# A change to a kernel

A Trainium2 kernel in Tile. Each change is traced through the code before it is run; then its result is given, and at the end why.

## The inputs

From the reference program:

~~~python
D_MODEL = 1024
BATCH = 1
SEQ = 512
DEPTH = 1
GLA_HEADS = 4
GLA_DK = 64
GLA_DV = 128
GLA_LOWRANK = 16
GLA_TAU = 16.0
GLA_CHUNK = 64
MOBA_HEADS = 8
MOBA_DH = 64
MOBA_BLOCK = 256
MOBA_TOPK = 3
MOBA_QCHUNK = 128
REL_BUCKETS = 32
REL_MAX_DIST = 128
MEM_LEN = 256
MEM_HEADS = 4
MEM_DH = 128
N_GROUPS = 4
EXPERTS_PER_GROUP = 8
N_EXPERTS = N_GROUPS * EXPERTS_PER_GROUP
TOPK_IN_GROUP = 2
D_EXPERT = 512
MOE_BLOCK = 128
EPS = 1e-6
GLA_QK = GLA_HEADS * GLA_DK
GLA_V = GLA_HEADS * GLA_DV
MOBA_W = MOBA_HEADS * MOBA_DH
MEM_W = MEM_HEADS * MEM_DH
IN_SPLITS = (GLA_QK, GLA_QK, GLA_V, GLA_V, GLA_LOWRANK, MOBA_W, MOBA_W, MOBA_W, D_MODEL, D_MODEL)
D_IN = sum(IN_SPLITS)
SPLIT_POINTS = tuple(sum(IN_SPLITS[:i + 1]) for i in range(len(IN_SPLITS) - 1))
kernel_name = 'hybrid_gla_moba_hmoe_block'
_drawn_inputs = setup_inputs
def setup_inputs(seed: int = 0) -> dict:
    key = jax.random.key(seed)
    ks = jax.random.split(key, 26)
    f32 = jnp.float32
    L = DEPTH
    def nrm(k, shape, scale):
        return jax.random.normal(k, shape, f32) * scale
    def gain(k, shape):
        return 1.0 + 0.02 * jax.random.normal(k, shape, f32)
    return {
        'x': nrm(ks[0], (BATCH, SEQ, D_MODEL), 1.0),
        'mem': nrm(ks[1], (BATCH, MEM_LEN, D_MODEL), 1.0),
        'g_mem': gain(ks[2], (D_MODEL,)),
        'rel_bias': nrm(ks[3], (REL_BUCKETS, MOBA_HEADS), 0.5),
        'g_mix': gain(ks[4], (L, D_MODEL)),
        'w_in': nrm(ks[5], (L, D_MODEL, D_IN), D_MODEL ** -0.5),
        'w_alpha_up': nrm(ks[6], (L, GLA_LOWRANK, GLA_QK), GLA_LOWRANK ** -0.5),
        'b_alpha': nrm(ks[7], (L, GLA_QK), 0.1),
        'g_gla_head': gain(ks[8], (L, GLA_HEADS, GLA_DV)),
        'w_proj_gla': nrm(ks[9], (L, GLA_V, D_MODEL), GLA_V ** -0.5),
        'w_proj_moba': nrm(ks[10], (L, MOBA_W, D_MODEL), MOBA_W ** -0.5),
        'w_out': nrm(ks[11], (L, D_MODEL, D_MODEL), D_MODEL ** -0.5),
        'g_cross': gain(ks[12], (L, D_MODEL)),
        'w_cq': nrm(ks[13], (L, D_MODEL, MEM_W), D_MODEL ** -0.5),
        'w_ckv': nrm(ks[14], (L, D_MODEL, 2 * MEM_W), D_MODEL ** -0.5),
        'w_co': nrm(ks[15], (L, MEM_W, D_MODEL), MEM_W ** -0.5),
        'g_moe': gain(ks[16], (L, D_MODEL)),
        'w_router_group': nrm(ks[17], (L, D_MODEL, N_GROUPS), D_MODEL ** -0.5),
        'b_router_group': nrm(ks[18], (L, N_GROUPS), 0.01),
        'w_router_expert': nrm(ks[19], (L, D_MODEL, N_EXPERTS), D_MODEL ** -0.5),
        'b_router_expert': nrm(ks[20], (L, N_EXPERTS), 0.01),
        'w_exp_gate': nrm(ks[21], (L, N_EXPERTS, D_MODEL, D_EXPERT), D_MODEL ** -0.5),
        'w_exp_up': nrm(ks[22], (L, N_EXPERTS, D_MODEL, D_EXPERT), D_MODEL ** -0.5),
        'w_exp_down': nrm(ks[23], (L, N_EXPERTS, D_EXPERT, D_MODEL), D_EXPERT ** -0.5),
        'g_final': gain(ks[24], (D_MODEL,)),
    }
def setup_inputs(seed=0):
    import zlib
    import numpy as np
    out = dict(_drawn_inputs(seed))
    spreads = {}
    factors = {'g_mem': 6.391,
     'g_gla_head': 3.826,
     'g_cross': 8.0,
     'b_router_group': 22.688,
     'b_router_expert': 26.8,
     'g_final': 8.145,
     'g_moe': 8.0}
    for name, (base, spread) in spreads.items():
        noise = np.random.default_rng([zlib.crc32(name.encode()), seed]).standard_normal(out[name].shape)
        drawn = base * np.exp(spread * noise) if base else spread * noise
        out[name] = __import__('jax').numpy.asarray(drawn.astype(out[name].dtype))
    for name, factor in factors.items():
        out[name] = (out[name] * factor).astype(out[name].dtype)
    return out
~~~

## The kernel

This version passes the check below. Parts that the changes do not touch are left out, as marked.

~~~python
import math
from contextlib import ExitStack
from itertools import islice
import numpy as np
import concourse.bass as bass
import concourse.tile as tile
from concourse import mybir
from concourse._compat import with_exitstack
F32 = mybir.dt.float32
F32R = mybir.dt.float32r
BF16 = mybir.dt.bfloat16
I16 = mybir.dt.int16
I32 = mybir.dt.int32
U8 = mybir.dt.uint8
U32 = mybir.dt.uint32
AF = mybir.ActivationFunctionType
ALU = mybir.AluOpType
AX = mybir.AxisListType
P = 128
T = 512
NT = T // P
D = 1024
KD = D // P
NE = 32
CAP = 64
ESTR = 512
NX = (2 * T) // CAP
MASKED = -1.0e30
LOWEST = -3.0e38
EPS = 1e-6
def _t5_buckets():
    n = np.arange(256)
    nf = np.maximum(n, 1).astype(np.float32)
    large = 16 + (np.log(nf / np.float32(16)) / np.float32(math.log(8.0)) * np.float32(16)).astype(np.int32)
    large = np.minimum(large, 31)
    return np.where(n < 16, n, large)
def _shape_constants():
# ... lines 38 to 42 left out
    row = np.concatenate([jcode, e512, np.arange(NE, dtype=np.float32), np.arange(NX, dtype=np.float32)])
    keep = np.concatenate(
        [np.eye(P, dtype=np.float32), np.tile(row, (P, 1)), (ESTR * (p // CAP) + p % CAP).astype(np.float32)[:, None]], axis=1
# ... lines 46 to 53 left out
C_KEEP, C_EARLY = _shape_constants()
def bcast_rows(ap, n):
    return bass.AP(tensor=ap.tensor, offset=ap.offset, ap=[[0, P], [1, n]])
@with_exitstack
def block_kernel(ctx, tc, x, mem, g_mem, rel_bias, g_mix, w_in, w_alpha_up, b_alpha, g_gla_head, w_proj_gla,
# ... lines 59 to 62 left out
    V, S, G, PE, SY = nc.vector, nc.scalar, nc.gpsimd, nc.tensor, nc.sync
# ... lines 64 to 67 left out
    cp = ctx.enter_context(tc.tile_pool(name="cp", bufs=1))
    bp = ctx.enter_context(tc.tile_pool(name="bp", bufs=NB))
    mp = ctx.enter_context(tc.tile_pool(name="mp", bufs=MB))
    sp = ctx.enter_context(tc.tile_pool(name="sp", bufs=4))
    pp = ctx.enter_context(tc.tile_pool(name="pp", bufs=8, space=bass.MemoryType.PSUM))
    dp = ctx.enter_context(tc.tile_pool(name="dp", bufs=1, space=bass.MemoryType.DRAM))
    ctx.enter_context(tc.manual_schedule(engines=MANUAL))
    def blk(name, shape, dt=F32):
        return bp.tile([P] + list(shape), dt, tag="b", name=name)
    def med(name, shape, dt=F32, parts=P):
        return mp.tile([parts] + list(shape), dt, tag="m", name=name)
    def small(name, shape, dt=F32):
        few = math.prod(shape) <= 8
        return sp.tile([P] + list(shape), dt, tag="few" if few else f"s_{name}", name=name, bufs=NS if few else 1)
    def ps(name, shape, parts=P):
        return pp.tile([parts] + list(shape), F32, tag="p", name=name)
    def cut(b):
        at = [0]
        def take(shape, dt=F32):
            size = math.prod(shape) * mybir.dt.size(dt) // 4
            o, at[0] = at[0], at[0] + size
            ap = b[:, o:at[0]]
            if dt != F32:
                ap = ap.bitcast(dt)
            return ap.rearrange("p (a b) -> p a b", b=shape[-1]) if len(shape) > 1 else ap
        return take
    def rows2(name, n, w=T, dt=F32):
        per = 1024 // w
        b = [blk(f"{name}{i}", [per, w], dt) for i in range(-(-n // per))]
        return [b[k // per][:, k % per, :] for k in range(n)]
    def hilo(name, n=KD, w=T):
        return rows2(name + "h", n, w, F32R), rows2(name + "l", n, w, F32R)
    def f(ap):
        return ap.bitcast(F32)
    def mm3(o, lh, ll, rh, rl, first, last):
        PE.matmul(o, lh, rh, start=first, stop=False)
        PE.matmul(o, lh, rl, start=False, stop=False)
        PE.matmul(o, ll, rh, start=False, stop=last)
    def mm(o, l, r, first=True, last=True, **kw):
        PE.matmul(o, l, r, start=first, stop=last, **kw)
    def tcol(t):
        return slice(t * P, (t + 1) * P)
    marks = set()
    def weave(main, fill):
        for req in main:
            if isinstance(req, str):
                while req not in marks:
                    next(fill)
            else:
                while req > 0:
                    step = next(fill, None)
                    if step is None:
                        break
                    req -= step
    def drain(*gens):
        for g in gens:
            for _ in g:
                pass
    def steps(g, n):
        for _ in range(n):
            next(g, None)
    plan, loaded, ready, used = [], [], [], [0]
    def wview(w):
        return w.rearrange("(k p) n -> p k n", p=P)
    def add_feat(w, c0, nt):
        for i in range(nt):
            plan.append((wview(w)[:, :, c0 + i * P:c0 + (i + 1) * P], KD, P))
    def add_rows(w, c0, n, kparts=(4, 4)):
        kk = 0
        for kn in kparts:
            plan.append((wview(w)[:, kk:kk + kn, c0:c0 + n], kn, n))
            kk += kn
# ... lines 140 to 160 left out
    def split(hi, lo, src, eng=V):
        S.activation(hi, src, AF.Copy)
        eng.tensor_tensor(lo, src, f(hi), op=ALU.subtract)
    def wload(n):
        while len(loaded) < min(n, len(plan)):
            src, k, w = plan[len(loaded)]
            raw = blk("wraw", [k, w])
            SY.dma_start(raw, src)
            loaded.append(raw)
    def wsplit(n, eng=V):
        wload(n)
        while len(ready) < min(n, len(plan)):
            _, k, w = plan[len(ready)]
            hi, lo = blk("whi", [k, w], F32R), blk("wlo", [k, w], F32R)
            split(hi, lo, loaded[len(ready)], eng)
            ready.append((hi, lo))
    def wnext(k, n):
        i = used[0]
        assert plan[i][1:] == (k, n), (i, plan[i][1:], k, n)
        used[0] += 1
        wload(i + 1 + AHEAD)
        wsplit(i + 1 + SAHEAD)
        return ready[i]
    keep = cp.tile([P, C_KEEP.shape[1]], F32, name="keep")
    x_in = [blk(f"xi{t}", [D]) for t in range(NT)]
    g_row = bp.tile([1, D], F32, tag="b", name="g_row")
# ... lines 187 to 196 left out
    ident = keep[:, 0:128]
# ... lines 198 to 211 left out
    neghalf = cp.tile([P, 4], F32, name="neghalf")
    ones_c = cp.tile([P, 1], BF16, name="ones_c")
# ... lines 214 to 220 left out
    gmask = first([4, P], U8)
    def keep_warm(n):
        o = ps("warm", [P])
        for _ in range(n):
            mm(o, ones_b, ones_b)
# ... lines 226 to 246 left out
    def norm_rows(rows, gain):
        return scaled_rows(rows, rms_scale(rows), gain)
    def scaled_rows(rows, r, gain):
        xr = blk("xr", [D])
        V.scalar_tensor_tensor(xr, rows, r, gain, op0=ALU.mult, op1=ALU.mult)
        return xr
    class Feat:
        def __init__(self, name, n=KD, w=T):
            self.per = 1024 // w
            self.hb = [blk(f"{name}h{i}", [self.per, w], F32R) for i in range(n // self.per)]
            self.lb = [blk(f"{name}l{i}", [self.per, w], F32R) for i in range(n // self.per)]
            self.hi = [self.hb[k // self.per][:, k % self.per, :] for k in range(n)]
            self.lo = [self.lb[k // self.per][:, k % self.per, :] for k in range(n)]
        def put(self, k0, cols, src):
            parts = [((k0 + j) // self.per, src[:, j:j + self.per, :]) for j in range(0, src.shape[1], self.per)]
            for b, part in parts:
                S.activation(self.hb[b][:, :, cols], part, AF.Copy)
            for b, part in parts:
                V.tensor_tensor(self.lb[b][:, :, cols], part, f(self.hb[b][:, :, cols]), op=ALU.subtract)
    def to_feat(xr, dst, t, between=lambda: None):
        for h in range(2):
            if h:
                between()
            t_ps = ps("tps", [4, P])
            for j in range(4):
                PE.transpose(t_ps[:, j, :], xr[:, (4 * h + j) * P:(4 * h + j + 1) * P], ident)
            dst.put(4 * h, tcol(t), t_ps)
    def feat(o, wh, wl, xh, xl, us=0.65):
        nk = len(xh)
        for k in range(nk):
            mm3(o, wh[:, k, :], wl[:, k, :], xh[k], xl[k], k == 0, k == nk - 1)
            yield us
    def in_feat(n, evac, src, mark=None, w=T):
        for i in range(n):
            wh, wl = wnext(KD, P)
            o = ps("fo", [w])
            yield from feat(o, wh, wl, src.hi, src.lo, 0.65 * w / T)
            evac(i, o)
        marks.add(mark)
# ... lines 286 to 300 left out
    rg, vg, qk = rows2("rg", NT), rows2("vg", NT), rows2("qk", 4)
# ... lines 302 to 305 left out
    V.tensor_tensor_reduce(out=junk[:, 1], in0=x_in[0][:, 512:], in1=x_in[0][:, 512:], scale=1.0 / D, scalar=EPS,
                           op0=ALU.mult, op1=ALU.add, accum_out=ssq[:, 1:2])
# ... lines 308 to 319 left out
    def between():
        r1.append(rms_scale(x_in[1]))
        wsplit(2)
# ... lines 323 to 360 left out
    tbd = dp.tile([8, P, 384], F32, name="tbd")
    tbias = []
    def load_bias():
        SY.dma_start(tbd, tb.rearrange("h (a u) -> h a u", a=1).to_broadcast([8, P, 384]))
        tbias.extend(rows2("tbias", 8, 256))
        tap = tbd[:, :, :]
        for h in range(8):
            SY.dma_start(tbias[h], bass.AP(tensor=tap.tensor, offset=tap.offset + 127 + P * 384 * h,
                                           ap=[[383, P], [1, 256]]))
# ... lines 370 to 388 left out
    def queries(i, o):
        rows = rows2(f"qm{i}", 2, dt=F32R)
        for a, own in enumerate(halves):
            S.activation(rows[a][own], o[own], AF.Copy, scale=0.125)
        for a, own in enumerate(halves):
            V.scalar_tensor_tensor(rows[a][halves[1 - a]], o[own], 0.125, f(rows[a][own]), op0=ALU.mult,
                                   op1=ALU.subtract)
            qmT.append(rows[a])
    def project():
        yield from in_feat(2, lambda i, o: S.activation(qk[2 + i], o, AF.Copy), hT)
        yield from in_feat(2, lambda i, o: S.activation(qk[i], o, AF.Copy, scale=0.125), hT, mark="qk")
        yield from in_rows(lambda t, o: S.activation(vg[t], o, AF.Copy), hT, mark="v")
        yield from in_feat(4, keys, hT)
        yield from in_feat(4, queries, hT)
        vm.extend(rows2("vm", NT))
        yield from in_rows(lambda t, o: S.activation(vm[t], o, AF.Copy), hT)
    gla_out = []
    def gla():
        at_ps = ps("at_ps", [T], parts=16)
        for t in range(NT):
            PE.transpose(at_ps[:, tcol(t)], alr[:, t, :], ident)
        alrT = med("alrT", [T], parts=17)
        G.memset(alrT, 1.0)
        V.tensor_copy(alrT[0:16, :], at_ps)
        ghb = med("ghb", [512])
        SY.dma_start(ghb, bcast_rows(g_gla_head, 512))
        yield 2.0
        loga = blk("loga", [NT, 256])
        zz, ab = [], []
        for i in range(2):
            z_ps = ps("z_ps", [2, 256])
            for j in range(2):
                mm(z_ps[:, j, :], alrT[:, tcol(2 * i + j)], wup)
            zz.append(z_ps.rearrange("p a b -> p (a b)"))
            ab.append(med("tmp", [512]))
            S.activation(ab[i], zz[i], AF.Abs)
        for i in range(2):
            S.activation(ab[i], ab[i], AF.Exp, scale=-1.0)
        for i in range(2):
            S.activation(ab[i], ab[i], AF.Ln, bias=1.0)
            V.scalar_tensor_tensor(loga[:, 2 * i:2 * i + 2, :].rearrange("p a b -> p (a b)"), zz[i], 0.0, ab[i],
                                   op0=ALU.min, op1=ALU.subtract)
        att = [blk(f"att{i}", [2, NT, P]) for i in range(2)]
        for i in range(2):
            G.memset(att[i], 0.0)
        yield "qk"
        q3, k4s, decs, st = [None] * 2, [None] * 2, [None] * 2, [None] * 2
        def c3(ap):
            return ap.rearrange("p (c t) -> p c t", t=64)
        for hp in range(2):
            b_ps = ps("b_ps", [T])
            for t in range(NT):
                mm(b_ps[:, tcol(t)], loga[:, t, tcol(hp)], tri)
            b_sb, dm, q1, k2 = rows2(f"gw{hp}", 4)
            q3[hp] = med("q3", [512])
            k4s[hp] = k4 = med("k4", [512])
            S.activation(b_sb, b_ps, AF.Copy, scale=1.0 / 16.0)
            bv = c3(b_sb)
            V.tensor_tensor(c3(dm), bv, bv[:, :, 31:32].to_broadcast([P, 8, 64]), op=ALU.subtract)
            S.activation(q1, dm, AF.Exp)
            S.activation(k2, dm, AF.Exp, scale=-1.0)
            V.tensor_tensor(q1, qk[hp], q1, op=ALU.mult)
            V.tensor_tensor(k2, qk[2 + hp], k2, op=ALU.mult)
            V.tensor_tensor(c3(dm), bv[:, :, 63:64].to_broadcast([P, 8, 64]), bv, op=ALU.subtract)
            S.activation(k4, dm, AF.Exp)
            V.tensor_tensor(k4, qk[2 + hp], k4, op=ALU.mult)
            decs[hp] = dec = small("dec", [8])
            S.activation(dec, bv[:, :, 63], AF.Exp)
            S.activation(q3[hp], b_sb, AF.Exp)
            V.tensor_tensor(q3[hp], qk[hp], q3[hp], op=ALU.mult)
            yield 6.0
            for half in range(2):
                sl = slice(64 * half, 64 * half + 64)
                a_ps = ps("a_ps", [NT, P])
                for t in range(NT):
                    mm(a_ps[:, t, :], k2[sl, tcol(t)], q1[sl, tcol(t)])
                V.copy_predicated(att[hp][:, half], gmask, a_ps)
            yield 1.0
            kr_ps = ps("kr_ps", [NT, P])
            for t in range(NT):
                PE.transpose(kr_ps[:, t, :], k4[:, tcol(t)], ident)
            kr = med("kr", [NT, P])
            V.tensor_copy(kr, kr_ps)
            yield GF[hp]
            yield "v"
            st[hp] = blk(f"st{hp}", [8, P])
            kv_ps = [ps(f"kv{i}", [4, P]) for i in range(2)]
            for c in range(7):
                rs = slice(64 * (c % 2), 64 * (c % 2) + 64)
                for half in range(2):
                    h = 2 * hp + half
                    mm(kv_ps[c % 2][64 * half:64 * half + 64, c // 2, :], kr[rs, c // 2, 64 * half:64 * half + 64],
                       vg[c // 2][rs, tcol(h)], skip_group_check=True)
            for c in range(7):
                kv = kv_ps[c % 2][:, c // 2, :]
                if c == 0:
                    V.tensor_copy(st[hp][:, 1, :], kv)
                else:
                    V.scalar_tensor_tensor(st[hp][:, c + 1, :], st[hp][:, c, :], dec[:, c:c + 1], kv, op0=ALU.mult,
                                           op1=ALU.add)
            yield 2.0
        for t in range(NT):
            G.tensor_tensor(rg[t], rg[t], ghb, op=ALU.mult)
        def finish(t, ot):
            t_ps = ps("ogt", [4, P])
            for h in range(4):
                PE.transpose(t_ps[:, h, :], ot[:, h, :], ident)
            og.put(0, tcol(t), t_ps)
        og = Feat("og", 4)
        gla_out.append(og)
        prev = None
        for t in range(NT):
            o_ps = [ps(f"o_ps{half}", [2, P]) for half in range(2)]
            sq = med("tmp", [4, P])
            for half in range(2):
                sl = slice(64 * half, 64 * half + 64)
                for hp in range(2):
                    h = 2 * hp + half
                    o = o_ps[half][:, hp, :]
                    mm(o, att[hp][:, half, t, :], vg[t][:, tcol(h)], True, False, skip_group_check=True)
                    for c in (2 * t, 2 * t + 1):
                        if c:
                            rs = slice(64 * (c % 2), 64 * (c % 2) + 64)
                            mm(o[rs], q3[hp][sl, c * 64:(c + 1) * 64], st[hp][sl, c, :], False, c == 2 * t + 1,
                               skip_group_check=True)
                S.activation(sq[:, half:4:2, :], o_ps[half], AF.Square)
            ss = small("ss4", [4])
            V.tensor_reduce(ss, sq, axis=AX.X, op=ALU.add)
            V.tensor_scalar(ss, ss, 1.0 / 128, EPS, op0=ALU.mult, op1=ALU.add)
            rr = small("rr4", [4])
            G.tensor_tensor(rr, ss, neghalf, op=ALU.pow)
            ot = med("ot", [4, P])
            for h in range(4):
                V.scalar_tensor_tensor(ot[:, h, :], o_ps[h % 2][:, h // 2, :], rr[:, h:h + 1], rg[t][:, tcol(h)],
                                       op0=ALU.mult, op1=ALU.mult)
            yield 2.5
            if prev:
                finish(*prev)
            prev = (t, ot)
        yield 2.0
        finish(*prev)
    fill = project()
    weave(gla(), fill)
# ... lines 532 to 536 left out
    def gates():
        for z in (zg, zm):
            z.extend(rows2("z", 8))
            yield from in_feat(8, lambda i, o: S.activation(z[i], o, AF.Copy), hT)
    def moba():
        def scores(hp, i):
            L = (i + 1) * P
            far = max(i - 1, 0) * P
            res = []
            for half in range(2):
                h = 2 * hp + half
                s_ps = ps("s_ps", [max(L, 256)])
                for part in range(2):
                    mm(s_ps, qmT[h][:, tcol(i)], kmT[h][part][:, 0:max(L, 256)], part == 0, part == 1)
                s_ps = s_ps[:, 0:L]
                pr = med("pr", [512])
                mx = small("mx", [2])
                if far:
                    V.tensor_reduce(mx[:, 1:2], s_ps[:, 0:far], axis=AX.X, op=ALU.max)
                V.tensor_tensor_reduce(out=pr[:, far:L], in0=s_ps[:, far:L],
                                       in1=tbias[h] if i else tbias[h][:, 128:256], scale=1.0,
                                       scalar=mx[:, 1:2] if far else MASKED, op0=ALU.add, op1=ALU.max,
                                       accum_out=mx[:, 0:1])
                nm = small("nm", [1])
# ... lines 561 to 567 left out
        def normalise(i, res):
            for pr, sm in res:
                if i > 1:
                    V.tensor_tensor(sm[:, 0:1], sm[:, 0:1], sm[:, 1:2], op=ALU.add)
                ri = small("ri", [1])
                V.reciprocal(ri, sm[:, 0:1])
                V.tensor_scalar(pr[:, 0:(i + 1) * P], pr[:, 0:(i + 1) * P], ri, None, op0=ALU.mult)
        def transposed(i, res, pts):
            for (pr, _), (pa, pb) in zip(res, pts):
                t_ps = ps("ptp", [i + 1, P])
                for j in range(i + 1):
                    PE.transpose(t_ps[:, j, :], pr[:, tcol(j)], ident)
                n = min(i + 1, 2)
                S.activation(pa[:, 0:n, tcol(i)], t_ps[:, 0:n, :], AF.Copy)
                if i > 1:
                    S.activation(pb[:, 0:i - 1, tcol(i - 2)], t_ps[:, 2:i + 1, :], AF.Copy)
        def values(hp, pts):
            o_ps = ps("mo_ps", [T])
            for j in range(NT):
                for half in range(2):
                    h = 2 * hp + half
                    sl = slice(64 * half, 64 * half + 64)
                    pa, pb = pts[half]
                    p_j = pa[:, j, j * P:] if j < 2 else pb[:, j - 2, (j - 2) * P:]
                    mm(o_ps[sl, j * P:], vm[j][:, h * 64:(h + 1) * 64], p_j, j == 0, j == NT - 1, skip_group_check=True)
            split(om.hi[hp], om.lo[hp], o_ps)
        items = [(hp, i) for hp in range(4) for i in range(NT)]
        prev = None
        for hp, i in items:
# ... lines 597 to 644 left out
    def out_half(c):
        wos = [wnext(2, 512) for q in range(4)]
        def part(o, t, ks):
            for k in ks:
                mm3(o, mT.hi[k][:, tcol(t)], mT.lo[k][:, tcol(t)], wos[k // 2][0][:, k % 2, :],
                    wos[k // 2][1][:, k % 2, :], k == 0, k == KD - 1)
        early = 2 if c == 0 else 0
        o = [ps("xo", [512]) for t in range(early)]
        for t in range(early):
            part(o[t], t, range(KD - 1))
        for t in range(NT):
            if t < early:
                part(o[t], t, [KD - 1])
            else:
                o.append(ps("xo", [512]))
                part(o[t], t, range(KD))
# ... lines 661 to 674 left out
    for _ in range(16):
# ... lines 676 to 679 left out
    def queries(h, o):
        split(qc[0][h], qc[1][h], o)
        if h == 1:
            S.activation(small("warm", [1]), neghalf[:, 0:1], AF.Exp)
        wsplit(used[0] + QW[h])
    drain(in_feat(4, queries, hc))
    wr = route([KD, 40])
    G.memset(wr[:, :, 4:8], 0.0)
    SY.dma_start(wr[:, :, 0:4], w_router_group[0].rearrange("(k p) n -> p k n", p=P))
    SY.dma_start(wr[:, :, 8:40], w_router_expert[0].rearrange("(k p) n -> p k n", p=P))
    rbias = route([40])
    G.memset(rbias[:, 4:8], LOWEST)
    SY.dma_start(rbias[:, 0:4], bcast_rows(b_router_group, 4))
    SY.dma_start(rbias[:, 8:40], bcast_rows(b_router_expert, 32))
    gmo = med("gmo", [P])[0:8, :]
    SY.dma_start(gmo, g_moe[0].rearrange("(k p) -> k p", p=P))
    gps = ps("gps", [8])
    PE.transpose(gps, gmo, ident[0:8, 0:8])
    gcol = cp.tile([P, KD], F32, name="gcol")
    V.tensor_copy(gcol, gps)
    gmo2 = med("gmo2", [256])[0:4, :]
    SY.dma_start(gmo2, g_moe[0].rearrange("(q p) -> q p", p=256))
    gps2 = ps("gps2", [2, 4])
    for j in range(2):
        PE.transpose(gps2[:, j, :], gmo2[:, j:256:2], ident[0:4, 0:4])
    gfeat = cp.tile([P, KD], F32, name="gfeat")
    V.tensor_copy(gfeat.rearrange("p (q j) -> p j q", j=2), gps2)
    V.tensor_tensor(wr, wr, gcol.rearrange("p (k a) -> p k a", a=1).to_broadcast([P, KD, 40]), op=ALU.mult)
    SC = 1.0 / math.sqrt(128.0)
    vc = blk("vc", [2, 512])
    xrh = [blk(f"xrh{t}", [D], F32R) for t in range(NT)]
    xrl = [blk(f"xrl{t}", [D], F32R) for t in range(NT)]
    lg = route([NT, 40])
    pr_c, pt_c, oc, wco, r2, hx, sc_c, ssq, x2o = {}, {}, {}, [], {}, {}, {}, {}, {}
    def c_scores(t):
        sc_c[t] = [ps("cs_ps", [2, 256]) for hh in range(2)]
        for h in range(4):
            mm3(sc_c[t][h // 2][:, h % 2, :], qc[0][h][:, tcol(t)], qc[1][h][:, tcol(t)], kc[0][:, h, :], kc[1][:, h, :],
                True, True)
    def c_exp(t):
        pr_c[t] = []
        for s_ps in sc_c.pop(t):
            nm = small("nm2", [2])
            V.tensor_reduce(nm, s_ps, axis=AX.X, op=ALU.max)
            V.tensor_scalar(nm, nm, -SC, None, op0=ALU.mult)
            pr = med("prc", [2, 256])
            sm = small("sm2", [2])
            for a in range(2):
                S.activation(pr[:, a, :], s_ps[:, a, :], AF.Exp, bias=nm[:, a:a + 1], scale=SC,
                             accum_out=sm[:, a:a + 1])
            pr_c[t].append((pr, sm))
    def c_normalise(t):
        for pr, sm in pr_c[t]:
            ri = small("ri2", [2])
            V.reciprocal(ri, sm)
            for a in range(2):
                V.tensor_scalar(pr[:, a, :], pr[:, a, :], ri[:, a:a + 1], None, op0=ALU.mult)
    def c_transpose(t):
        pt_c[t] = ptc = blk("ptc", [4, 2, P])
        for hh, (pr, _) in enumerate(pr_c.pop(t)):
            t_ps = ps("ptc_ps", [4, P])
            for a in range(2):
                for j in range(2):
                    PE.transpose(t_ps[:, 2 * a + j, :], pr[:, a, tcol(j)], ident)
            S.activation(ptc[:, 2 * hh:2 * hh + 2].rearrange("p a j q -> p (a j) q"), t_ps, AF.Copy)
    def c_values(t):
        ptc = pt_c.pop(t)
        o_ps = ps("co_ps", [4, P])
        for h in range(4):
            for j in range(2):
                mm(o_ps[:, h, :], vc[:, j, tcol(h)], ptc[:, h, j, :], j == 0, j == 1)
        oc[t] = med("och", [4, P], F32R), med("ocl", [4, P], F32R)
        split(*oc[t], o_ps)
    def c_out(t, c):
        if c == 0:
            hx[t] = blk("hx", [KD, P])
            ssq[t] = small("ss2", [2])
        och, ocl = oc[t]
        o = ps("x2o", [512])
        for k in range(4):
            w = wco[2 * c + k // 2]
            mm(o, och[:, k, :], w[0][:, k % 2, :], k == 0, False)
            mm(o, och[:, k, :], w[1][:, k % 2, :], False, False)
        for k in range(4):
            mm(o, ocl[:, k, :], wco[2 * c + k // 2][0][:, k % 2, :], False, k == 3)
        x2o[t, c] = o
    def c_residual(t, c):
        xs = x_sb[t][:, 512 * c:512 * c + 512]
        V.tensor_tensor(xs, x2o.pop((t, c)), xs, op=ALU.add)
        junk = med("sqj", [512])
        S.activation(junk, xs, AF.Square, scale=1.0 / math.sqrt(D), accum_out=ssq[t][:, c:c + 1])
    def c_feat(t, h):
        t_ps = ps("hx_ps", [4, P])
        for j in range(4):
            PE.transpose(t_ps[:, j, :], x_sb[t][:, (4 * h + j) * P:(4 * h + j + 1) * P], ident)
        S.activation(hx[t][:, 4 * h:4 * h + 4, :], t_ps, AF.Copy)
    def c_logits(t):
        l_ps = ps("l_ps", [40])
        for k in range(KD):
            mm(l_ps, hx[t][:, k, :], wr[:, k, :], k == 0, k == KD - 1)
        V.scalar_tensor_tensor(lg[:, t, :], l_ps, r2[t], rbias, op0=ALU.mult, op1=ALU.add)
    def c_scale(t):
        ms = small("ms", [1])
        V.scalar_tensor_tensor(ms, ssq[t][:, 0:1], EPS, ssq[t][:, 1:2], op0=ALU.add, op1=ALU.add)
        r2[t] = small("rr", [1])
        G.tensor_tensor(r2[t], ms, neghalf[:, 0:1], op=ALU.pow)
    def paired(x):
        return x.rearrange("a (q p j) -> a q j p", p=P, j=2)
    def c_high(t):
        S.activation(xrh[t].rearrange("a (q j p) -> a q j p", p=P, j=2), paired(x_sb[t]), AF.Copy, scale=r2[t])
    def c_low(t):
        for q in range(KD // 2):
            h = slice(2 * q * P, 2 * (q + 1) * P)
            lo, hi = (x[t][:, h].rearrange("a (j p) -> a j p", j=2) for x in (xrl, xrh))
            V.scalar_tensor_tensor(lo, x_sb[t][:, h].rearrange("a (p j) -> a j p", j=2), r2[t], f(hi), op0=ALU.mult,
                                   op1=ALU.subtract)
    def load_gate_up(e, to=None):
        for i, (q, w) in enumerate((q, w) for q in range(4) for w in (w_exp_gate, w_exp_up)):
            b = to[i % len(to)] if to else blk("we", [2, 512])
            SY.dma_start(b, wexp(w, e, 2 * q, 2 * q + 2))
            yield b
    def load_down(e, to=None):
        for q in range(4):
            b = to[q % len(to)].rearrange("p k n -> p (k n)") if to else blk("we", [D])
            SY.dma_start(b.rearrange("p (k n) -> p k n", k=1), wexp(w_exp_down, e, q, q + 1))
            yield b
    def load_down_halves(e):
        for c in range(2):
            for q in range(2):
                b = blk("we", [2, 512])
                rows = w_exp_down[0][e][2 * q * P:(2 * q + 2) * P, 512 * c:512 * c + 512]
                SY.dma_start(b, rows.rearrange("(k p) n -> p k n", p=P))
                yield b
    blocks = [[] for _ in range(NE)]
    eloads, elimit = [0], [SPILL[2]]
    def load_pairs():
        for p in range(NE // 2):
            pair = 2 * p, 2 * p + 1
            for loads, n in ((load_gate_up, 2), (load_down_halves if p == NE // 2 - 1 else load_down, 1)):
                each = [loads(e) for e in pair]
                for q in range(4):
                    for e, load in zip(pair, each):
                        for b in islice(load, n):
                            blocks[e].append(b)
                            yield
    pair_loads = load_pairs()
    def eload(n):
        while eloads[0] < min(n, elimit[0]):
            next(pair_loads)
            eloads[0] += 1
    def wexp(w, e, k0, k1):
        rows = w[0][e] if isinstance(e, int) else w[0][e].rearrange("a k n -> (a k) n")
        return rows[k0 * P:k1 * P, :].rearrange("(p k) n -> p k n", p=P)
    def rt(name, shape, dt=F32):
        return cp.tile([P] + list(shape), dt, name="rt_" + name)
    def bc(ap, shape):
        return ap.to_broadcast([P] + shape)
# ... lines 837 to 839 left out
    OH = [route([NT, NE]) for i in range(2)]
    OHb = rt("OHb", [NT, NE], BF16)
    code = rt("code", [NT, 2])
    def first_max(i, vals, t):
        V.max(top[i][:, t, :], vals)
        at = small("at", [8], U32)
        V.max_index(at, top[i][:, t, :], vals)
        pos = small("pos", [1])
        V.tensor_copy(pos, at[:, 0:1])
        return pos
    def c_route(t):
        g = first_max(0, lg[:, t, 0:8], t)
        pen = small("pen", [4, 1])
        V.tensor_scalar(pen[:, :, 0], e32[:, 0:4], g, MASKED, op0=ALU.not_equal, op1=ALU.mult)
        el = small("el", [NE])
        V.tensor_tensor(el.rearrange("p (g j) -> p g j", g=4), lg[:, t, 8:40].rearrange("p (g j) -> p g j", g=4),
                        bc(pen, [4, 8]), op=ALU.add)
        V.tensor_scalar(OH[0][:, t, :], e32, first_max(1, el, t), None, op0=ALU.is_equal)
        el2 = small("el2", [NE])
        V.scalar_tensor_tensor(el2, OH[0][:, t, :], MASKED, el, op0=ALU.mult, op1=ALU.add)
        V.tensor_scalar(OH[1][:, t, :], e32, first_max(2, el2, t), None, op0=ALU.is_equal)
        V.tensor_tensor(OHb[:, t, :], OH[0][:, t, :], OH[1][:, t, :], op=ALU.add)
    def c_code(t):
        rk_ps = ps("rk_ps", [NE])
        mm(rk_ps, ones_b, e4, True, False)
        for s in range(t):
            mm(rk_ps, ones_b, OHb[:, s, :], False, False)
        mm(rk_ps, upper, OHb[:, t, :], False, True)
        for i in range(2):
            junk = small("rkj", [NE])
            V.tensor_tensor_reduce(out=junk, in0=rk_ps, in1=OH[i][:, t, :], scale=1.0, scalar=0.0, op0=ALU.mult,
                                   op1=ALU.add, accum_out=code[:, t, i:i + 1])
    def tile_hots(oh, rel, t, ns, a=None):
        a = med("oha", [ns]) if a is None else a
        V.tensor_scalar(a, jc[:, 0:ns], rel[:, t, 0:1], None, op0=ALU.is_equal)
        V.scalar_tensor_tensor(oh[:, t, :], jc[:, 0:ns], rel[:, t, 1:2], a, op0=ALU.is_equal, op1=ALU.add)
    def c_gather_part(t, kk, q):
        for a in range(2):
            mm(g0[kk][:, a, :], (xrh, xrl)[q][t][:, tcol(2 * kk + a)], oh[:, t, :], t == 0 and a == 0 and q == 0,
               t == NT - 1 and q == 1, skip_group_check=True)
    def c_gather(t, kks=range(KD // 2)):
        for kk in kks:
            if t == 0:
                g0[kk] = ps("g_ps", [2, 4 * CAP])
            for q in range(2):
                if not (t == NT - 1 and q == 0):
                    c_gather_part(t, kk, q)
            if t == NT - 1:
                k = 2 * kk
                S.activation(xT[k], g0[kk][:, 0, :], AF.Copy, scale=gfeat[:, k:k + 1])
                V.tensor_scalar(xT[k + 1], g0[kk][:, 1, :], gfeat[:, k + 1:k + 2], None, op0=ALU.mult)
    ge, gs, ex, den = (route([NT, n]) for n in (4, 1, 1, 1))
# ... lines 892 to 894 left out
    def c_weights():
        V.tensor_tensor(ge, gl, bc(gm, [NT, 4]), op=ALU.subtract)
        V.tensor_tensor(ex, m2, m1, op=ALU.subtract)
        S.activation(ge, ge, AF.Exp)
        S.activation(ex, ex, AF.Exp)
        V.tensor_reduce(gs, ge, axis=AX.X, op=ALU.add)
        V.scalar_tensor_tensor(den, ex, 1.0, gs, op0=ALU.add, op1=ALU.mult)
        V.reciprocal(wts[:, :, 0:1], den)
        V.tensor_tensor(wts[:, :, 1:2], wts[:, :, 0:1], ex, op=ALU.mult)
        V.tensor_scalar(sid, e512, pslot, None, op0=ALU.add)
    def c_bcast():
        cw.extend((med("codes", [2, T], I16), blk("wts", [2, T])))
        for q, src in enumerate((code, wts)):
            for i in range(2):
                b_ps = ps("cb_ps", [T])
                for t in range(NT):
                    PE.transpose(b_ps[:, tcol(t)], bc(src[:, t, i:i + 1], [P]), ident)
                S.activation(cw[q][:, i, :], b_ps, AF.Copy)
                yield
    g0, oh = {}, blk("oh", [NT, 4 * CAP], F32R)
    xT = rows2("xT", KD, 4 * CAP)
    vgen = in_rows(lambda t, o: S.activation(vc[:, t, :], o, AF.Copy), mn, nt=2)
    c_scores(0)
    c_exp(0)
    c_scores(1)
    c_exp(1)
    steps(vgen, 8)
    c_normalise(0)
    c_normalise(1)
    drain(vgen)
    wco.extend(wnext(2, 512) for _ in range(2))
    eload(PRE[0])
    c_transpose(0)
    c_scores(2)
    c_transpose(1)
    c_values(0)
    wco.extend(wnext(2, 512) for _ in range(2))
    c_scores(3)
    c_exp(2)
    for t in range(NT):
        c_out(t, 0)
        if t:
            c_route(t - 1)
        else:
            c_normalise(2)
        c_residual(t, 0)
        c_out(t, 1)
        c_residual(t, 1)
        if t + 1 < NT:
            c_values(t + 1)
        else:
            eload(PRE[2])
            c_gather(0, [2, 3])
        if t:
            c_low(t - 1)
        c_scale(t)
        if t:
            c_code(t - 1)
            tile_hots(oh, code, t - 1, 4 * CAP)
        if t == NT - 1:
            c_gather(1, LATE[0])
        c_feat(t, 0)
        if t == NT - 1:
            c_gather(1, LATE[1])
        c_feat(t, 1)
        c_high(t)
        if t == 0:
            c_exp(3)
            c_normalise(3)
        if t + 2 < NT:
            c_transpose(t + 2)
        if t == 1:
            eload(PRE[1])
        if t == 2:
            c_gather(0, [0, 1])
        c_logits(t)
    c_route(NT - 1)
    c_gather(1, LATE[2])
    c_gather(2)
    c_code(NT - 1)
    tile_hots(oh, code, NT - 1, 4 * CAP)
    c_low(NT - 1)
    for kk in range(KD // 2):
        c_gather_part(NT - 1, kk, 0)
    bcast = c_bcast()
    steps(bcast, 2)
    c_weights()
    c_gather(NT - 1)
    S.activation(small("warm", [1]), neghalf[:, 0:1], AF.Silu)
    spilled = []
    def spill_list():
        ct_ps = ps("ct_ps", [NE])
        for t in range(NT):
            mm(ct_ps, ones_b, OHb[:, t, :], t == 0, t == NT - 1)
        extra = rt("extra", [NE])
        V.tensor_scalar(extra, ct_ps, float(CAP), None, op0=ALU.is_gt)
# ... lines 991 to 1000 left out
        yield
        le = med("le", [NX, NE])
        cum_b = bc(cum.rearrange("p (a n) -> p a n", a=1), [NX, NE])
        V.tensor_tensor(le, cum_b, bc(ix.rearrange("p (x a) -> p x a", a=1), [NX, NE]), op=ALU.is_le)
        xe = rt("xe", [NX])
        V.tensor_reduce(xe, le, axis=AX.X, op=ALU.add)
        yield
        V.tensor_tensor(le, cum_b, le, op=ALU.mult)
        xb = rt("xb", [NX])
        V.tensor_reduce(xb, le, axis=AX.X, op=ALU.max)
        yield
        V.tensor_tensor(xb, ix, xb, op=ALU.subtract)
        V.tensor_scalar(xb, xb, 1.0, float(CAP), op0=ALU.add, op1=ALU.mult)
        V.scalar_tensor_tensor(xb, xe, float(ESTR), xb, op0=ALU.mult, op1=ALU.add)
# ... lines 1015 to 1018 left out
    def group_hots(g):
        rel = small("rel", [NT, 2])
        V.tensor_scalar(rel, code, -float(4 * ESTR * g), None, op0=ALU.add)
        oh = blk("oh", [NT, 4 * CAP], F32R)
        for t in range(NT):
            tile_hots(oh, rel, t, 4 * CAP)
        return oh
    def gather(oh, xT, ns, to=None):
        for k in range(KD):
            if len(xT) == k:
                xT.extend(rows2("xT", 4, ns))
            o = to[k % 2] if to else ps("g_ps", [ns])
            for t in range(NT):
                for q, src in enumerate((xrh, xrl)):
                    mm(o, src[t][:, tcol(k)], oh[:, t, :], t == 0 and q == 0, t == NT - 1 and q == 1)
            S.activation(xT[k], o, AF.Copy, scale=gfeat[:, k:k + 1])
            yield
    def slot_rows(codes, n=P, oa=None):
        ot, oa = med("ot", [T], F32R)[0:n], (med("oa", [T]) if oa is None else oa)[0:n]
        c0, c1 = (cw[0][0:n, i, :] for i in range(2))
        V.tensor_scalar(oa, c0, codes, None, op0=ALU.is_equal)
        V.scalar_tensor_tensor(ot, c1, codes, oa, op0=ALU.is_equal, op1=ALU.add)
        ws = small("ws", [2])[0:n]
        for i, c in enumerate((c0, c1)):
            V.scalar_tensor_tensor(oa, c, codes, cw[1][0:n, i, :], op0=ALU.is_equal, op1=ALU.mult,
                                   accum_out=ws[:, i:i + 1])
        V.tensor_tensor(ws[:, 0:1], ws[:, 0:1], ws[:, 1:2], op=ALU.add)
        return ot, ws
    def gate_up(gu, k, xk, ws):
        for q in range(2):
            for x, w, own in zip(xk, ws, halves):
                mm(gu[q][own], x, w[2 * (k // 2) + q][:, k % 2, :], k == 0, k == KD - 1, skip_group_check=True)
    def hidden(gu, ws, n=P, hid=None):
        hid = (med("hid", [4, P]) if hid is None else hid)[0:n]
        row = hid.rearrange("p a b -> p (a b)")
        S.activation(row, gu[0][0:n], AF.Silu)
        V.scalar_tensor_tensor(row, row, ws[:, 0:1], gu[1][0:n], op0=ALU.mult, op1=ALU.mult)
        return hid
    def hidden_t(hid, n=P, t_ps=None):
        t_ps = ps("ht_ps", [4, n]) if t_ps is None else t_ps
        for a in range(4):
            PE.transpose(t_ps[:, a, :], hid[:, a, :], ident[0:n, 0:n])
        hid_t = med("hid_t", [4, n])
        S.activation(hid_t, t_ps, AF.Copy)
        return hid_t
    def down(y_ps, hid_t, ft, ws, cs=(0, 1)):
        for c in cs:
            for i, (w, own) in enumerate(zip(ws, halves)):
                mm(y_ps[c][own], hid_t[:, ft, 64 * i:64 * i + 64], w[8 + ft][:, 512 * c:512 * c + 512], ft == 0,
                   ft == 3, skip_group_check=True)
    def rows_hilo(y, n=P, parts=None):
        parts = [a[0:n] for a in parts or (med("yh", [512], F32R), med("yl", [512], F32R))]
        split(*parts, y[0:n])
        return parts
    def product(o, ot, t, y, first=True):
        for i in range(2):
            mm(o, ot[:, tcol(t)], y[i], first and i == 0, i == 1)
    def combine(ot, ys, to=None):
        for t in range(NT):
            for c, y in ys.items():
                o = to[t] if to else ps("c_ps", [512])
                product(o, ot, t, y)
                xs = x_sb[t][:, 512 * c:512 * c + 512]
                V.tensor_tensor(xs, o, xs, op=ALU.add)
                yield t, c
# ... lines 1084 to 1114 left out
    NP = NE // 2
# ... lines 1116 to 1176 left out
    def x_part(i, t):
        a, n = ranges[i]
        return x_sb[t][:, a:a + n]
    def y_part(i):
        return y_ps[i][:, 0:ranges[i][1]]
    def last_down(i, fts):
        a, n = ranges[i]
        c, a = divmod(a, 512)
        for ft in fts:
            for e, (b, own) in enumerate(zip(w, halves)):
                mm(y_ps[i][own, 0:n], hid_t[:, ft, 64 * e:64 * e + 64], b[8 + 2 * c + ft // 2][:, ft % 2, a:a + n],
                   ft == 0, ft == 3, skip_group_check=True)
    y = [[med(q, [n], F32R) for q in ("yh", "yl")] for _, n in ranges]
    def high(i):
        S.activation(y[i][0], y_part(i), AF.Copy)
    def low(i):
        V.tensor_tensor(y[i][1], y_part(i), f(y[i][0]), op=ALU.subtract)
    def products(i):
        n = ranges[i][1]
        o = [ps("c_ps", [512 // n, n]) for _ in range(NT * n // 512)]
        o = [b[:, q, :] for b in o for q in range(512 // n)]
        for t in range(NT):
            product(o[t], ot, t, y[i])
        return o
    def add(o, i, t):
        V.tensor_tensor(x_part(i, t), o[t], x_part(i, t), op=ALU.add)
    def square(i, t):
        S.activation(blk("sqj", [512])[:, 0:ranges[i][1]], x_part(i, t), AF.Square, scale=1.0 / math.sqrt(D),
                     accum_out=ssq[t][:, i:i + 1])
    def gains(t):
        G.tensor_tensor(xo[t][:, 0:512], x_part(0, t), gf[:, 0:512], op=ALU.mult)
    def scale(t):
        ms = small("ms", [1])
        V.tensor_reduce(ms, ssq[t], axis=AX.X, op=ALU.add)
        G.tensor_tensor(r[t], ms, neghalf[:, 0:1], op=ALU.pow)
    def low_half(t):
        S.activation(xo[t][:, 0:512], xo[t][:, 0:512], AF.Copy, scale=r[t])
    def high_half(t):
        V.scalar_tensor_tensor(xo[t][:, 512:], x_sb[t][:, 512:], r[t], gf[:, 512:], op0=ALU.mult, op1=ALU.mult)
# ... lines 1216 to 1238 left out
        add(o2, 2, t)
        square(2, t)
        if t >= 2:
            scale(t - 2)
    for t in range(NT):
        if t == 0:
            scale(2)
        low_half(t)
        high_half(t)
        if t == 0:
            scale(3)
        if t + 1 < NT:
            SY.dma_start(out[tcol(t), :], xo[t])
    S.dma_start(out[tcol(t), 0:512], xo[t][:, 0:512])
    SY.dma_start(out[tcol(t), 512:], xo[t][:, 512:])
WIDE = 2, 2, 2, 2
SPILL = 15, 2, 376
MEM_AT, WOS = (0, 1), {5: 4, 6: 4}
LATE = [], [], range(4)
BC_AT = 2
GF = (2.0, 8.0)
KDUP = "SV"
QW = (0, 3, 4, 4)
NB = 48
WARM = (14, 12)
DEPTH = 35, 33
OH_AT = 3
AHEAD, SAHEAD = 4, 2
FILL = (4, 3), (5, 3), (5, 4), (5, 4)
MANUAL = None
PRE = (8, 16, 16)
MB = 13
NS = 24
_INS = ['x', 'mem', 'g_mem', 'rel_bias', 'g_mix', 'w_in', 'w_alpha_up', 'b_alpha', 'g_gla_head', 'w_proj_gla',
        'w_proj_moba', 'w_out', 'g_cross', 'w_cq', 'w_ckv', 'w_co', 'g_moe', 'w_router_group', 'b_router_group',
        'w_router_expert', 'b_router_expert', 'w_exp_gate', 'w_exp_up', 'w_exp_down', 'g_final']
_OUTS = [((1, 512, 1024), 'float32')]
def kernel(**inputs):
    import concourse.bacc as _bacc
    import concourse.tile as _tile
    from concourse.bass_utils import run_bass_kernel_spmd as _run
    nc = _bacc.Bacc("TRN2", target_bir_lowering=False, num_devices=1, dynamic_dma_scratch_size=1024)
    arrays, args = {}, []
    named = [(name, np.ascontiguousarray(inputs[name])) for name in _INS]
    for name, a in named + [("c_keep", C_KEEP), ("c_early", C_EARLY)]:
        arrays[f"in_{name}_dram"] = a
        args.append(nc.dram_tensor(f"in_{name}_dram", a.shape, mybir.dt.from_np(a.dtype), kind="ExternalInput").ap())
    for i, (shape, dtype) in enumerate(_OUTS):
        dt = mybir.dt.from_np(np.dtype(dtype))
        args.append(nc.dram_tensor(f"out_{i}_dram", shape, dt, kind="ExternalOutput").ap())
# ... lines 1289 to 1293 left out
~~~

## The check

Each version is built for the chip and then run in the instruction-level simulator with its race detector on. The run must end, and the outputs must be finite and agree with the reference within bounds. A version can fail by a data race, a semaphore race, a deadlock, NaN or inf, wrong values, a read of memory that it has not written, or a refusal by the build. The simulator fills memory that was never written with NaN and refuses most reads of bytes that still belong to an earlier tile. Tile gives a tile its slot at its first write; tiles of one tag take their slots in the order in which the code first writes them, while other ready work may be reordered; a deadlock over slots is found when the kernel is built. The race detector takes semaphore waits and drains, with what follows from them, as order. Queue order serves between TensorE's matmuls and transposes, except in the row-tile case below; on another engine it does not order a compute instruction's write after an earlier compute instruction's read, whatever the distance. It also counts as data races, when nothing orders them, two engines on one PSUM bank and 32-partition quadrant, reads included; two matmuls from different row tiles of one tiling mode into one bank and quadrant; and two Pool instructions in which different Q7 cores both read or both write the same 16 partitions, the cores being counted from each operand's start partition. A wait on an engine's compute instruction covers its earlier compute instructions. Most reads of SBUF or PSUM bytes last written under another tensor's name are refused, padding included.

## Change 1, to the kernel above

~~~diff
--- before.py
+++ after.py
@@ -457,12 +457,13 @@
             S.activation(q3[hp], b_sb, AF.Exp)
             V.tensor_tensor(q3[hp], qk[hp], q3[hp], op=ALU.mult)
             yield 6.0
+            a_ps = [ps("a_ps", [NT, P]) for half in range(2)]
+            for t in range(NT):
+                for half in range(2):
+                    sl = slice(64 * half, 64 * half + 64)
+                    mm(a_ps[half][:, t, :], k2[sl, tcol(t)], q1[sl, tcol(t)])
             for half in range(2):
-                sl = slice(64 * half, 64 * half + 64)
-                a_ps = ps("a_ps", [NT, P])
-                for t in range(NT):
-                    mm(a_ps[:, t, :], k2[sl, tcol(t)], q1[sl, tcol(t)])
-                V.copy_predicated(att[hp][:, half], gmask, a_ps)
+                V.copy_predicated(att[hp][:, half], gmask, a_ps[half])
             yield 1.0
             kr_ps = ps("kr_ps", [NT, P])
             for t in range(NT):
@@ -500,17 +501,19 @@
         for t in range(NT):
             o_ps = [ps(f"o_ps{half}", [2, P]) for half in range(2)]
             sq = med("tmp", [4, P])
+            for hp in range(2):
+                for half in range(2):
+                    mm(o_ps[half][:, hp, :], att[hp][:, half, t, :], vg[t][:, tcol(2 * hp + half)], hp == 0, False,
+                       skip_group_check=True)
+            for hp in range(2):
+                for i in range(2):
+                    for half in range(2):
+                        c = 2 * t + (i + half) % 2
+                        sl, rs = (slice(64 * a, 64 * a + 64) for a in (half, c % 2))
+                        if c:
+                            mm(o_ps[half][rs, hp, :], q3[hp][sl, c * 64:(c + 1) * 64], st[hp][sl, c, :], False, True,
+                               skip_group_check=True)
             for half in range(2):
-                sl = slice(64 * half, 64 * half + 64)
-                for hp in range(2):
-                    h = 2 * hp + half
-                    o = o_ps[half][:, hp, :]
-                    mm(o, att[hp][:, half, t, :], vg[t][:, tcol(h)], True, False, skip_group_check=True)
-                    for c in (2 * t, 2 * t + 1):
-                        if c:
-                            rs = slice(64 * (c % 2), 64 * (c % 2) + 64)
-                            mm(o[rs], q3[hp][sl, c * 64:(c + 1) * 64], st[hp][sl, c, :], False, c == 2 * t + 1,
-                               skip_group_check=True)
                 S.activation(sq[:, half:4:2, :], o_ps[half], AF.Square)
             ss = small("ss4", [4])
             V.tensor_reduce(ss, sq, axis=AX.X, op=ALU.add)
@@ -705,6 +708,11 @@
     gfeat = cp.tile([P, KD], F32, name="gfeat")
     V.tensor_copy(gfeat.rearrange("p (q j) -> p j q", j=2), gps2)
     V.tensor_tensor(wr, wr, gcol.rearrange("p (k a) -> p k a", a=1).to_broadcast([P, KD, 40]), op=ALU.mult)
+    take = cut(med("lts", [512]))
+    lt, sel = [take([P]) for _ in range(2)], take([40])
+    for b in lt:
+        G.memset(b, 0.0)
+    V.tensor_tensor(sel, ident[:, 0:40], ident[:, 64:104], op=ALU.add)
     SC = 1.0 / math.sqrt(128.0)
     vc = blk("vc", [2, 512])
     xrh = [blk(f"xrh{t}", [D], F32R) for t in range(NT)]
@@ -774,9 +782,15 @@
             PE.transpose(t_ps[:, j, :], x_sb[t][:, (4 * h + j) * P:(4 * h + j + 1) * P], ident)
         S.activation(hx[t][:, 4 * h:4 * h + 4, :], t_ps, AF.Copy)
     def c_logits(t):
+        lt_ps = ps("lt_ps", [P])
+        for k in range(KD):
+            mm(lt_ps[64 * (k % 2):64 * (k % 2) + 40], wr[:, k, :], hx[t][:, k, :], k < 2, k >= KD - 2,
+               skip_group_check=True)
+        S.activation(lt[t % 2][0:40], lt_ps[0:40], AF.Copy)
+        V.tensor_copy(lt[t % 2][64:104], lt_ps[64:104])
+    def c_sum(t):
         l_ps = ps("l_ps", [40])
-        for k in range(KD):
-            mm(l_ps, hx[t][:, k, :], wr[:, k, :], k == 0, k == KD - 1)
+        mm(l_ps, lt[t % 2], sel)
         V.scalar_tensor_tensor(lg[:, t, :], l_ps, r2[t], rbias, op0=ALU.mult, op1=ALU.add)
     def c_scale(t):
         ms = small("ms", [1])
@@ -934,6 +948,7 @@
     for t in range(NT):
         c_out(t, 0)
         if t:
+            c_sum(t - 1)
             c_route(t - 1)
         else:
             c_normalise(2)
@@ -968,6 +983,8 @@
         if t == 2:
             c_gather(0, [0, 1])
         c_logits(t)
+    c_gather(1, [0])
+    c_sum(NT - 1)
     c_route(NT - 1)
     c_gather(1, LATE[2])
     c_gather(2)
@@ -1254,7 +1271,7 @@
 WIDE = 2, 2, 2, 2
 SPILL = 15, 2, 376
 MEM_AT, WOS = (0, 1), {5: 4, 6: 4}
-LATE = [], [], range(4)
+LATE = [], [], range(1, 4)
 BC_AT = 2
 GF = (2.0, 8.0)
 KDUP = "SV"
~~~

### Trace

1. The diff, hunk by hunk.
- Hunk 1: two `a_ps` tiles (tag "p", 8 slots) are live together, and the matmuls alternate `half` inside `t`.
- Hunk 2: the `o_ps[half]` matmuls are reordered. `start` becomes `hp == 0`, and the state matmuls all carry `start=False, stop=True`.
- Hunk 3: a new `med("lts", [512])` (tag "m", `MB = 13`) is cut into `lt[0]`, `lt[1]` and `sel`. It gets two Pool memsets and one VectorE add.
- Hunk 4: `c_logits` accumulates transposed logits in `lt_ps` at partitions 0..39 and 64..103. ScalarE and VectorE copy them out. A new `c_sum` folds them with `sel`.
- Hunks 5, 6, 7: `c_sum` calls are added, and `c_gather(1, [0])` moves out of `LATE[2]`.

2. Hunk 1: do two row tiles write one bank? `half = 0` takes operands from partitions 0..63 and writes `a_ps[0]`. `half = 1` takes 64..127 and writes `a_ps[1]`. `[NT, P]` fp32 is 4·128·4 = 2048 bytes, one bank each, and two live tiles do not share a bank. Each bank therefore sees one row tile. Every matmul has start and stop set and writes its own 128 columns. Each start clears bits and leaves data, so t = 0..3 all survive to `copy_predicated`.

3. Hunk 1, slots: `b_ps` has its only read (`S.activation(b_sb, b_ps, ...)`) earlier, and both `z_ps` tiles were read before `yield "qk"`. The weave filler holds one `fo` tile in `in_feat`. `in_rows` is partly left out. In the printed lines the two `a_ps` tiles stay well inside 8 slots, and both are read before the next `yield`.

4. Hunk 2, written-bits. The Trainium skill, page "PSUM — Partial Sum Buffer", states that a first matmul clears the bits over the whole bank on the quadrants it writes, and that a later matmul overwrites where the bit is clear and adds where it is set. Bank `o_ps[0]` at t = 1 runs as follows.
- hp = 0, start, 128 partitions: clears the bank, then writes columns 0..127.
- hp = 1, no start: the bits of columns 128..255 are clear, so it overwrites and sets them.
- State matmuls: i = 0 gives c = 2, rs = 0..63. i = 1 gives c = 3, rs = 64..127. Both add onto set bits, for each hp.

For `half = 1`, i = 0 gives c = 3 and i = 1 gives c = 2, so both chunks are covered. At t = 0, c = 0 is skipped as before, and c = 1 is added once per (hp, half). At t = 3, c = 6 and c = 7 read `st[hp][:, 6..7]`, which the loop `c in range(7)` writes as `c + 1`. The sums equal the old ones.

5. Hunk 2, row tiles: the state matmuls into `o_ps[half]` always use `sl` of that `half`, so each bank gets one 64-row tile. The full-row `att` matmuls are a different tiling mode and precede them in TensorE program order. The repeated `stop=True` changes no bit according to the same page, and each of these calls carries `skip_group_check=True`. `Square` now follows all matmuls of both banks.

6. Hunk 3, layout: `take` gives `lt[0]` columns 0..127, `lt[1]` columns 128..255 and `sel` columns 256..295, inside 512. The two memsets write disjoint columns over all 128 partitions, each core on its own 16. Rows 40..63 and 104..127 of `lt` stay 0 under the name `lts`, so the 128-partition read in `c_sum` meets written bytes. `sel[p, n] = ident[p, n] + ident[p, 64 + n]` is 1 at p = n and p = 64 + n. Both inputs start at partition 0.

7. Hunk 3, slots: `lts` holds one "m" slot until `c_sum(NT - 1)`. Before the loop the printed peak is four `prc` tiles from `c_exp(0)` and `c_exp(1)`, with `gmo` and `gmo2` already read. At t = 0 the live tiles are two `oc[0]`, two `prc` of tile 2, `sqj`, two `oc[1]` and two `prc` of tile 3, at most 9. With `lts` that is 10 of 13. Long-lived "m" tiles from left-out lines cannot be counted, so a small deadlock risk remains.

8. Hunk 4, accumulation. k = 0 starts at partitions 0..39 and clears quadrants 0 and 1. k = 1 starts at 64..103 and clears quadrants 2 and 3. The two groups share no quadrant. k = 2, 4, 6 add into the first group and k = 3, 5, 7 into the second. All operands span 128 rows, so there is one row tile, and the output starts 0 and 64 are legal column positions. `wr[:, k, :]` is [128, 40] and `hx[t][:, k, :]` is [128, 128], giving [40, 128].

9. Hunk 4, evacuation: do ScalarE and VectorE meet on one bank and quadrant? `lt_ps[0:40]` lies in quadrants 0 and 1, and `lt_ps[64:104]` lies in quadrants 2 and 3. The pair is disjoint by quadrant, and Tile also serialises two engines on one bank of a tensor. Both reads touch only partitions the matmuls wrote. Each copy keeps its start partition, 0 or 64, on input and output, and the 40 partitions from 64 end at 103.

10. `c_sum`: `mm(l_ps, lt, sel)` gives out[token, n] = lt[n, token] + lt[64 + n, token], the even plus the odd partial sum, in plain fp32 as the old matmul was. Columns 4..7 come from the zeroed `wr[:, :, 4:8]`, and `LOWEST` enters only through `rbias` after the matmul, so no infinity is multiplied by zero.

11. Buffer rotation. `c_logits(0)` writes `lt[0]` at the end of trip 0, and `c_sum(0)` reads it early in trip 1. `c_logits(2)` rewrites it at the end of trip 2, after that read, a dependency that Tile tracks on `lts`. `lt[1]` is written in trip 1, read in trip 2, written in trip 3 and read by `c_sum(NT - 1)`. Every `c_route(t)` directly follows `c_sum(t)`. `r2[t]` (tag "few", `NS = 24`) lives a few calls longer. It was already held until `c_low(t)`, which comes later still.

12. Gather order. `c_gather(1, [0])` and `range(1, 4)` together cover kk = 0..3 once. `g0[0]` was started in trip 2, and `oh[:, 1]`, `xrl[1]` were written in trip 2. For `g0[0]` the order stays t = 0, 1, 2, 3.

13. PSUM slots in trip 3 and after. Four `g0` tiles stay live from `c_gather(0, [2, 3])`. In trip 3 `c_sum(2)` runs with `g0[0]`, `g0[1]`, one `x2o` and `l_ps`, 4 tiles. At the end of trip 3 the four `g0` tiles and `lt_ps`, then `l_ps` after `lt_ps` is read, make 5 of 8. In trip 1 `sc_c[3]` is already released by `c_exp(3)` in trip 0. Each new tile's readers come before any later allocation that could need its slot.

14. Weighing. The printed lines show no certain fault. The riskiest new access is the ScalarE and VectorE read pair on the `lt_ps` bank, closed by the slices `lt_ps[0:40]` and `lt_ps[64:104]` in different quadrants. Next is the unstarted hp = 1 matmul, closed by the start at `hp == 0` over all 128 partitions. The open risk is the extra "m" slot. The forecast is a pass.

Verdict before the run: it passes the check (chance of passing: 82 in 100).

### Result

The version passed the check. It also gave the right result on a Trainium2 chip.

## Why change 1 passed

A near version failed with a data race:

~~~text
PsumBankConflict: PSUM bank conflict (core 0): PE WRITE(l_ps_4180) and the earlier PE WRITE(l_ps_4180) both use PSUM bank 3, partitions 0-31, and nothing orders them: the earlier instruction is PE instruction #2251 and engine PE is only synchronized with PE instructions through #2250. PSUM collision: two Tensor Engine matmuls from different row tiles (stationary operands at SBUF partitions 0 and 64, tiling mode 64x128) write the same PSUM bank quadrant (partitions 0-127 and 0-127) without ordering. The PE array runs different row tiles of one tiling mode concurrently; on trn2 this is NRT error 1004 (PSUM_COLLISION) at 4 or more fp32 columns per matmul and silently wrong sums at 1-2 columns.
[cut]
~~~

From that version to this one:

~~~diff
--- before.py
+++ after.py
@@ -709,4 +709,9 @@
     V.tensor_copy(gfeat.rearrange("p (q j) -> p j q", j=2), gps2)
     V.tensor_tensor(wr, wr, gcol.rearrange("p (k a) -> p k a", a=1).to_broadcast([P, KD, 40]), op=ALU.mult)
+    take = cut(med("lts", [512]))
+    lt, sel = [take([P]) for _ in range(2)], take([40])
+    for b in lt:
+        G.memset(b, 0.0)
+    V.tensor_tensor(sel, ident[:, 0:40], ident[:, 64:104], op=ALU.add)
     SC = 1.0 / math.sqrt(128.0)
     vc = blk("vc", [2, 512])
@@ -778,15 +783,13 @@
         S.activation(hx[t][:, 4 * h:4 * h + 4, :], t_ps, AF.Copy)
     def c_logits(t):
-        lt_ps, l_ps = ps("lt_ps", [P]), ps("l_ps", [40])
+        lt_ps = ps("lt_ps", [P])
         for k in range(KD):
             mm(lt_ps[64 * (k % 2):64 * (k % 2) + 40], wr[:, k, :], hx[t][:, k, :], k < 2, k >= KD - 2,
                skip_group_check=True)
-        lt = med("lt", [P])
-        for i in range(2):
-            rs = slice(64 * i, 64 * i + 40)
-            (S.activation(lt[rs], lt_ps[rs], AF.Copy) if i else V.tensor_copy(lt[rs], lt_ps[rs]))
-        for i in range(2):
-            rs = slice(64 * i, 64 * i + 40)
-            mm(l_ps, lt[rs], ident[rs, rs], i == 0, i == 1)
+        S.activation(lt[t % 2][0:40], lt_ps[0:40], AF.Copy)
+        V.tensor_copy(lt[t % 2][64:104], lt_ps[64:104])
+    def c_sum(t):
+        l_ps = ps("l_ps", [40])
+        mm(l_ps, lt[t % 2], sel)
         V.scalar_tensor_tensor(lg[:, t, :], l_ps, r2[t], rbias, op0=ALU.mult, op1=ALU.add)
     def c_scale(t):
@@ -946,4 +949,5 @@
         c_out(t, 0)
         if t:
+            c_sum(t - 1)
             c_route(t - 1)
         else:
@@ -980,4 +984,6 @@
             c_gather(0, [0, 1])
         c_logits(t)
+    c_gather(1, [0])
+    c_sum(NT - 1)
     c_route(NT - 1)
     c_gather(1, LATE[2])
@@ -1266,5 +1272,5 @@
 SPILL = 15, 2, 376
 MEM_AT, WOS = (0, 1), {5: 4, 6: 4}
-LATE = [], [], range(4)
+LATE = [], [], range(1, 4)
 BC_AT = 2
 GF = (2.0, 8.0)
~~~

The fold of the even and odd partial logits into `l_ps` is where this change could most easily have broken. The near version folded them with `mm(l_ps, lt[rs], ident[rs, rs], i == 0, i == 1)`. Its operands start at partition 0 for i = 0 and at 64 for i = 1, so two row tiles write the same `l_ps` bank on partitions 0..127. The message names this: two PE writes of `l_ps_4180`, stationary operands at partitions 0 and 64, tiling mode 64x128. Likely these are the two trips of that loop.

The rule comes from the message: different row tiles of one tiling mode run concurrently, so queue order does not separate them. The Trainium skill, page "PSUM — Partial Sum Buffer", agrees and reports error 1004 from 4 fp32 columns upward; `l_ps` has 40. The near version on a chip: not run.

The passing version folds with one matmul, `mm(l_ps, lt[t % 2], sel)`, over all 128 rows, so one row tile writes the bank. `G.memset(b, 0.0)` keeps rows 40..63 and 104..127 written and zero, and `sel` holds 1 at rows n and 64 + n. The `lt_ps` matmuls stand in both versions; their operands `wr[:, k, :]` and `hx[t][:, k, :]` span 128 rows.

The trace in hindsight. Steps 6 and 10 decided it: the zeroed `lt`, `sel` and the single fold matmul. They checked values and written bytes, and did not state that this matmul avoids two row tiles on `l_ps`; steps 2, 5 and 8 tested that rule elsewhere. Step 14 ranked the `lt_ps` read pair as riskiest, which the near version's message does not name.

Step 7 is false in "two `oc[1]` and two `prc` of tile 3, at most 9": `oc[0]` is last read in `c_out(0, 1)`, before `c_values(1)` writes `oc[1]`. The printed peak at t = 0 is 6, or 7 with `lts`. Step 11 is false in "lives a few calls longer": the last read of `r2[t]` is `c_low(t)`, which comes after `c_sum(t)` and stands where it stood before the change.

Steps 3 and 7 rested on left-out lines; the pass settles both slot doubts.

To carry over. When partial sums held at partitions 0 and 64 are folded by matmul, check the start partition and row count of each matmul's operands: two row tiles of one tiling mode must not write one PSUM bank and quadrant unordered. Where one 128-row matmul does the fold, check that the rows outside the parts are written and finite, and zero in at least one operand.
